# A change to a kernel

A Trainium2 kernel in raw Bass for eight cores. Each change is traced through the code before it is run; then its result is given, and at the end why.

## The inputs

From the reference program:

~~~python
D_MODEL = 2048
BATCH = 1
SEQ = 512
DEPTH = 1
HEAD_DIM = 128
N_Q_HEADS = 8
N_KV_HEADS = 2
GQA_GROUP = N_Q_HEADS // N_KV_HEADS
ATTN_WIDTH = N_Q_HEADS * HEAD_DIM
KV_WIDTH = N_KV_HEADS * HEAD_DIM
WINDOW = 128
BLOCK = 128
N_BUCKETS = 32
MAX_DISTANCE = 128
HY_WIDTH = D_MODEL - ATTN_WIDTH
HY_ORDER = 2
SHORT_CONV = 3
POS_BANDS = 16
POS_EMB = 1 + 2 * POS_BANDS
FILTER_HIDDEN = 64
FAST_DECAY_PCT = 0.3
SLOW_DECAY_PCT = 1.5
DECAY_TARGET = 1e-2
MIX_WIDTH = ATTN_WIDTH + HY_WIDTH
IN_COLS = ATTN_WIDTH + 2 * KV_WIDTH + (HY_ORDER + 1) * HY_WIDTH
NORM_GROUP = 128
N_KEYS = 128
N_EXPERTS = N_KEYS * N_KEYS
PEER_HEADS = 8
PEER_QDIM = 256
PEER_QHALF = PEER_QDIM // 2
PEER_TOPK = 16
PEER_CHUNK = 128
NEG = -1e30
kernel_name = "hymba_swa_hyena_peer_deepnorm"
_drawn_inputs = setup_inputs
def setup_inputs(seed: int = 0) -> dict:
    key = jax.random.key(seed)
    ks = iter(jax.random.split(key, 40))
    beta = (8.0 * DEPTH) ** (-0.25)
    def nrm(shape, scale):
        return jax.random.normal(next(ks), shape, jnp.float32) * scale
    L = DEPTH
    return {
        "x": nrm((BATCH, SEQ, D_MODEL), 1.0),
        "ln0_g": 1.0 + nrm((D_MODEL,), 0.02),
        "ln0_b": nrm((D_MODEL,), 0.02),
        "rel_bias": nrm((N_BUCKETS, N_Q_HEADS), 0.5),
        "w_in": nrm((L, D_MODEL, IN_COLS), D_MODEL ** -0.5),
        "sink": nrm((L, N_Q_HEADS), 0.5),
        "conv_w": nrm((L, SHORT_CONV, (HY_ORDER + 1) * HY_WIDTH), 0.6),
        "conv_b": nrm((L, (HY_ORDER + 1) * HY_WIDTH), 0.02),
        "f_w1": nrm((L, POS_EMB, FILTER_HIDDEN), POS_EMB ** -0.5),
        "f_b1": nrm((L, FILTER_HIDDEN), 0.1),
        "f_freq1": 1.0 + nrm((L, FILTER_HIDDEN), 0.1),
        "f_w2": nrm((L, FILTER_HIDDEN, FILTER_HIDDEN), FILTER_HIDDEN ** -0.5),
        "f_b2": nrm((L, FILTER_HIDDEN), 0.1),
        "f_freq2": 1.0 + nrm((L, FILTER_HIDDEN), 0.1),
        "f_w3": nrm((L, FILTER_HIDDEN, HY_ORDER * 2 * HY_WIDTH), FILTER_HIDDEN ** -0.5),
        "hy_bias": nrm((L, HY_ORDER, HY_WIDTH), 0.1),
        "mix_norm_g": 1.0 + nrm((L, MIX_WIDTH), 0.02),
        "w_out": nrm((L, MIX_WIDTH, D_MODEL), beta * MIX_WIDTH ** -0.5),
        "ln1_g": 1.0 + nrm((L, D_MODEL), 0.02),
        "ln1_b": nrm((L, D_MODEL), 0.02),
        "peer_wq": nrm((L, D_MODEL, PEER_HEADS * PEER_QDIM), D_MODEL ** -0.5),
        "peer_subkeys": nrm((L, 2, N_KEYS, PEER_QHALF), PEER_QHALF ** -0.5),
        "peer_u": nrm((L, N_EXPERTS, D_MODEL), D_MODEL ** -0.5),
        "peer_v": nrm((L, N_EXPERTS, D_MODEL), beta),
        "ln2_g": 1.0 + nrm((L, D_MODEL), 0.02),
        "ln2_b": nrm((L, D_MODEL), 0.02),
    }
def setup_inputs(seed=0):
    import zlib
    import numpy as np
    out = dict(_drawn_inputs(seed))
    spreads = {}
    factors = {'sink': 64.0, 'ln2_g': 8.071, 'ln2_b': 7.757}
    for name, (base, spread) in spreads.items():
        noise = np.random.default_rng([zlib.crc32(name.encode()), seed]).standard_normal(out[name].shape)
        drawn = base * np.exp(spread * noise) if base else spread * noise
        out[name] = __import__('jax').numpy.asarray(drawn.astype(out[name].dtype))
    for name, factor in factors.items():
        out[name] = (out[name] * factor).astype(out[name].dtype)
    return out
~~~

## The kernel

This version passes the check below. Parts that the changes do not touch are left out, as marked.

~~~python
import math
from contextlib import ExitStack
import numpy as np
import concourse.bass as bass
from concourse import mybir
F32 = mybir.dt.float32
F32R = mybir.dt.float32r
U32 = mybir.dt.uint32
ALU = mybir.AluOpType
ACT = mybir.ActivationFunctionType
AX_X = mybir.AxisListType.X
CORES = 8
P = 128
D = 2048
T = 512
KC = D // P
TT = T // P
OWN = T // CORES
OWN_AT = 128
WIN = 320
NQ, NKV = 8, 2
PAIRS_Q = NQ // 2
HY = 1024
# ... lines 24 to 27 left out
NFILT = 64
PH, TOPK, NKEYS = 8, 16, 128
PICKS = PH // 2 * TOPK
HALF = 1024
WB = 2 * HALF
RAW = 4
SLOTS = 3
ALPHA = 2.0 ** 0.25
NEG = -1e30
LOWEST = -3.0e38
# ... lines 38 to 41 left out
UNIT = 256
UNITS = 2 * HY // UNIT
KB = 1024
class Scope(ExitStack):
    def __init__(self, nc, at, prefix="", last=False):
        super().__init__()
        self.prefix, self.last = prefix, last
        self.nc, self.at, self.base = nc, int(at), -(-nc.sbuf_base // 64) * 64
    def sb(self, name, shape, dt=F32):
        tile = self.nc.alloc_sbuf_tensor_at(self.prefix + name, shape, dt, offset=self.base + self.at)
        self.at += -(-4 * math.prod(shape[1:]) // 64) * 64
        assert self.base + self.at <= self.nc.sbuf_usable_end, name
        return tile
    def ps(self, name, shape):
        return self.enter_context(self.nc.psum_tensor(self.prefix + name, shape, F32))
    def sem(self, name):
        sem = self.enter_context(self.nc.semaphore(self.prefix + name))
        if not self.last:
            self.callback(self.nc.sync.sem_clear, sem)
        return sem
class Chain:
    def __init__(self, engine, sem):
        self.engine, self.sem, self.links = engine, sem, 0
# ... lines 65 to 74 left out
    def __init__(self, s, name, raw, raw_landed, weights, split, n_blocks):
        self.raw, self.raw_landed, self.weights, self.split, self.n = raw, raw_landed, weights, split, n_blocks
        self.places = split.shape[1]
        self.hi_ready = s.sem(f"{name}_hi_ready")
        self.lo_ready = [s.sem(f"{name}_lo_ready{i}") for i in range(2)]
        self.block_done = s.sem(f"{name}_block_done")
# ... lines 81 to 97 left out
    def low(self, engine, i):
        if i < 2 * self.n:
            engine.wait_ge(self.hi_ready, i + 1)
            engine.tensor_tensor(self.part(i, 1), self.raw[:, i % RAW, :], self.part(i, 0).bitcast(F32), ALU.subtract
                                 ).then_inc(self.lo_ready[i % 2], 1)
    def wait_block(self, pe, n):
        for half in range(2):
            pe.wait_ge(self.lo_ready[half], n + 1)
class GroupNorm:
    def __init__(self, s, small, name, groups, ready):
        n = groups * OWN
        self.ready = ready
        self.squares = small.sb(f"{name}_squares", [P, n])
        self.rms = small.sb(f"{name}_rms", [P, n])
        self.eps = small.sb(f"{name}_eps", [P, 1])
        self.eps_set = s.sem(f"{name}_eps_set")
        self.mixed = s.sem(f"{name}_mixed")
        self.squared = s.sem(f"{name}_squared")
        self.summed = s.sem(f"{name}_summed")
        self.rooted = s.sem(f"{name}_rms_ready")
    def set_eps(self, dve):
        dve.memset(self.eps[:, :], 1e-6).then_inc(self.eps_set, 1)
# ... lines 120 to 127 left out
    def root(self, act, sums, i):
# ... lines 129 to 133 left out
        act.activation(self.rms[:, :], sums, ACT.Sqrt, bias=self.eps[:, :], scale=1.0 / P).then_inc(self.rooted, 1)
# ... lines 135 to 138 left out
class RowNorm:
    def __init__(self, s, small, name, rows):
        self.rows = rows
        self.stats = small.sb(f"{name}_stats", [P, 4, 6])
        self.mv = small.sb(f"{name}_meanvar", [P, 2])
        self.std = small.sb(f"{name}_std", [P, 1])
        self.rstd = small.sb(f"{name}_rstd", [P, 1])
        self.shift = small.sb(f"{name}_shift", [P, 1])
        self.eps = small.sb(f"{name}_eps", [P, 1])
        self.eps_set = s.sem(f"{name}_eps_set")
# ... lines 149 to 156 stand in the diff
        n = self.rows
        dve.bn_aggr(self.mv[0:n, :], self.stats[0:n, :, :]).then_inc(self.var_ready, 1)
    def root(self, act):
        n = self.rows
        act.wait_ge(self.eps_set, 1)
        act.wait_ge(self.var_ready, 1)
        act.activation(self.std[0:n, :], self.mv[0:n, 1:2], ACT.Sqrt, bias=self.eps[0:n, :]).then_inc(self.std_ready, 1)
    def scale(self, dve, link):
# ... lines 165 to 167 left out
        dve.tensor_scalar(self.shift[0:n, :], self.mv[0:n, 0:1], self.rstd[0:n, :], -1.0, ALU.mult, ALU.mult
                          ).then_inc(self.ready, 1)
# ... lines 170 to 206 left out
def opening_stage(nc, early_at, prelude_at, w_at, a, xs, y_norm, consts, hidden, hidden_parts, bias, bias_landed, rcol, g_stored, w):
    with Scope(nc, early_at) as early, Scope(nc, prelude_at) as pre, Scope(nc, w_at) as s:
        X0 = early.sb("h0", [P, TT, D])
# ... lines 210 to 213 left out
        rows = pre.sb("bias_rows_sb", [NQ, 512])
# ... lines 215 to 217 left out
        cols = pre.sb("filter_cols", [P, 4])
# ... lines 219 to 228 left out
        s.at = w_at + 4 * 2 * SLOTS * WB
        G = s.sb("spectrum_piece", [P, 2, 2, 2, UNIT])
# ... lines 231 to 237 left out
        mv = s.sb("norm0_meanvar", [P, TT, 2])
        std = s.sb("norm0_std", [P, TT])
        rstd = s.sb("norm0_rstd", [P, TT])
        shift = s.sb("norm0_shift", [P, TT])
        eps = s.sb("norm0_eps", [P, 1])
# ... lines 243 to 250 left out
        w3_landed = [s.sem(f"w3_landed{p}") for p in range(UNITS // 2)]
# ... lines 252 to 262 left out
        reduced = s.sem("sin_arg_ready")
# ... lines 264 to 270 stand in the diff
        scaled = s.sem("norm0_scale_ready")
        normed = s.sem("norm0_rows_ready")
        turned = s.sem("norm0_bank_turned")
        y_ready = s.sem("norm0_gained")
# ... lines 275 to 288 left out
        TASKS = opening_tasks()
# ... lines 290 to 296 left out
        def _(sp):
# ... lines 298 to 338 left out
            for u in range(UNITS):
                o, c = unit(u)
                for j in range(2):
# ... lines 342 to 345 left out
                    sp.dma_start(a["spectra"][o, 2 * (c // UNIT) + j], G[:, m % 2, :, :, :]).then_inc(g_stored[m % 2], 16)
                if u in (0, 2):
# ... lines 348 to 350 left out
                    sp.wait_ge(decayed, TT * (2 * i - 2))
# ... lines 352 to 361 stand in the diff
            for task, i in TASKS:
# ... lines 363 to 611 left out
    after = {("hy", 0): [("values", 0), ("queries", 0)], ("hy", 1): [("scores", 0)], ("hy", 4): [("queries", 1)],
             ("hy", 10): [("x2_side", 0), ("attn_squares", 0)], ("hy", 11): [("attn_norm", 0)],
             ("hy", 13): [("x2_side", 1)]}
# ... lines 615 to 620 left out
    for n, (kind, i) in enumerate(block_order()):
# ... lines 622 to 626 left out
def projection_stage(nc, at, w, xs, own, mixT, consts, bias, bias_landed, a, v_tok, x1_tok, x2,
                     rcol, gain, g_stored, hidden_at, bias_at, halves_at, attn_halves, conv_ahead):
    with Scope(nc, at) as s, Scope(nc, hidden_at) as dead, Scope(nc, bias_at) as after_bias, \
# ... lines 630 to 655 left out
        nm = s.sb("neg_max", [P, 1])
# ... lines 657 to 662 stand in the diff
        T_ps = s.ps("turned_probs", [P, 512])
# ... lines 664 to 668 left out
        norm = GroupNorm(s, after_bias, "attn_norm", NQ, attn_normed)
# ... lines 670 to 686 left out
        turned = s.sem("probs_turned")
# ... lines 688 to 690 left out
        centre = s.sem("conv_centre_ready")
# ... lines 692 to 697 stand in the diff
        N_TABLES = 7
        ORDER, TASKS = block_order(), projection_tasks()
        own_seg = OWN_AT // SEG
# ... lines 701 to 705 left out
        def _(sp):
            sp.dma_start(taps[:, :, :], a["conv_w"]).then_inc(tables, 16)
            sp.dma_start(tap_bias[:, :], a["conv_b"]).then_inc(tables, 16)
            sp.dma_start(key_mask[:, :], a["key_mask"].partition_broadcast(P)).then_inc(tables, 16)
            sp.dma_start(seam[:, :], a["seam"].partition_broadcast(P)).then_inc(tables, 16)
# ... lines 711 to 724 left out
        def _(pe):
            def wide_block(n, kind, i):
# ... lines 727 to 732 left out
                cols = T if kind == "hy" else WIN
                out = acc[:, b % BANKS, 0:cols]
                for k in range(KC):
                    rows = slice(k * P, (k + 1) * P)
                    hi, lo = w.block(n)[:, 0, rows], w.block(n)[:, 1, rows]
                    pe.matmul(out, hi, xs[:, 0, k, 0:cols], start=k == 0, stop=False)
# ... lines 739 to 744 stand in the diff
                if kind == "q" and i == 0:
# ... lines 746 to 751 left out
                for x in range(4):
# ... lines 753 to 758 stand in the diff
                        mm = pe.matmul(own_acc[:, :], both, lo, start=False, stop=last)
                    else:
                        at = slice(OWN_AT - 1, OWN_AT - 1 + SIDE)
# ... lines 762 to 830 left out
        def _(dve):
            links = Chain(dve, chain)
            def prepare():
                dve.wait_ge(tables, 16 * N_TABLES)
# ... lines 835 to 840 stand in the diff
                NS = NSEG - 1
# ... lines 842 to 850 left out
            def side_taps(b, j):
# ... lines 852 to 865 left out
                dve.tensor_tensor(ends, ends, edges[:, :, :], ALU.add).then_inc(done, 1)
            def x2_convolution():
# ... lines 868 to 873 left out
                for x in (0, 2):
                    links.link(dve.tensor_tensor(side[:, :, :], x2_raw[:, :, x:x + OWN],
                                                 w2[:, :, x:x + 1].to_broadcast([P, HC, OWN]), ALU.mult))
                    links.link(dve.tensor_tensor(x2[:, :, :], x2[:, :, :], side[:, :, :], ALU.add))
# ... lines 878 to 883 stand in the diff
                if task == "block":
# ... lines 885 to 890 stand in the diff
                    for b in range(2):
                        dve.wait_ge(g_stored[b], 16 * UNITS)
                    for g, bank in enumerate((T_ps, S_ps)):
                        dve.tensor_copy(vtok[:, g, 0:2, :].rearrange("p x c -> p (x c)"), bank[:, 0:2 * P])
                        last = dve.tensor_copy(vtok[0:OWN, g, 2, :], bank[0:OWN, 2 * P:3 * P])
                    last.then_inc(v_ready, 1)
                elif task == "scores":
                    dve.wait_ge(scored, i + 1)
                    dve.scalar_tensor_tensor(sc[:, :], S_ps[:, 0:WIN], SCALE, bias[:, i, :], ALU.mult,
                                             ALU.add).then_inc(scores_read, 1)
# ... lines 901 to 921 left out
# ... lines 922 to 933 stand in the diff
                    kind, n = ORDER[i]
                    act.wait_ge(w.block_done, i + 1)
                    if kind == "kv":
                        act.activation(kv[:, n, :], acc[:, n % BANKS, 0:WIN], ACT.Copy).then_inc(kv_kept, 1)
                    elif kind == "hy":
                        if n >= RING:
                            act.wait_ge(conv_turned, n - RING + 1)
                        act.activation(conv[:, n % RING, :], acc[:, big_index(kind, n) % BANKS, :], ACT.Identity,
                                       scale=taps[:, n, 1:2], bias=tap_bias[:, n:n + 1]).then_inc(centre, 1)
# ... lines 943 to 996 left out
class LongConvs:
    PIECES = [(c, j) for c in range(HY // UNIT) for j in range(2)]
    NP = len(PIECES)
# ... lines 1000 to 1006 left out
    def __init__(self, s, work, dft, idft, G, Y, acc, z_tok, x1_tok, dft_landed, g_landed):
        self.dft, self.idft, self.G, self.Y, self.acc = dft, idft, G, Y, acc
        self.z_tok, self.x1_tok, self.dft_landed, self.g_landed = z_tok, x1_tok, dft_landed, g_landed
        self.even = work.sb("input_even", [P, 2, 2, UNIT])
        self.prod = work.sb("products", [P, 4, 2, 2, UNIT])
        self.im_part = work.sb("imaginary_part", [P, 4, 2, UNIT])
        self.idft_landed = s.sem("idft_landed")
        self.u_ready = s.sem("input_pieces_ready")
        self.even_kept = s.sem("input_even_kept")
        self.folded = s.sem("input_sums_ready")
        self.im_by_im = s.sem("imaginary_by_imaginary_ready")
        self.multiplied = s.sem("spectra_multiplied")
        self.re_ready = s.sem("real_products_ready")
        self.im_ready = s.sem("imaginary_products_ready")
        self.y_ready = s.sem("output_spectrum_ready")
        self.convolved = s.sem("convolved")
        self.gated = s.sem("convolution_gated")
# ... lines 1024 to 1075 left out
        G, prod, im_part = self.G[:, m % 4], self.prod[:, m % 4], self.im_part[:, m % 4]
# ... lines 1077 to 1105 left out
        first, second = prod[:, :, 0, :], prod[:, :, 1, :]
        engine.tensor_tensor(self.Y[:, c, j, :, 0, :], first, second, ALU.add)
        engine.tensor_tensor(self.Y[:, c, j, :, 1, :], first, second, ALU.subtract).then_inc(self.y_ready, 1)
class Mixing:
    OUT_BANK = 2
    BACK_BANKS = (2, 6)
    def __init__(self, s, small, z_small, normed_small, convs, w, acc, mixT, x2, attn_halves, consts, gain):
        self.convs, self.w, self.acc, self.mixT, self.x2 = convs, w, acc, mixT, x2
        self.attn_halves, self.consts, self.gain = attn_halves, consts, gain
        self.z2 = z_small.sb("own_convolved", [OWN, 2, 512])
        self.mix = normed_small.sb("mix_twice", [P, HC, 2, OWN])
        self.landed = [s.sem(f"w_out_landed{k}") for k in range(HC)]
        self.back_ready = s.sem("own_back_ready")
        self.kept = s.sem("own_back_kept")
        self.turned = s.sem("own_back_turned")
        self.mix_ready = s.sem("hyena_mix_ready")
        self.norm = GroupNorm(s, small, "hyena_norm", 4, self.mix_ready)
        self.product_done = s.sem("out_rows_done")
        self.out_ready = s.sem("out_ready")
# ... lines 1125 to 1144 left out
    def out(self, q):
        return self.acc[:, self.OUT_BANK + q, :]
# ... lines 1147 to 1170 left out
    def product(self, pe, k, quarters=range(4)):
        if k == 0:
            pe.wait_ge(self.mix_ready, 1)
        pe.wait_ge(self.landed[k], 16)
        for q in quarters:
            mm = self.rows_product(pe, k, q)
        if q == 3:
            mm.then_inc(self.product_done, 1)
# ... lines 1179 to 1181 left out
    def last_products(self, pe):
        pe.wait_ge(self.mix_ready, 2)
        for q in range(4):
            for k in range(HC // 2, HC):
                if q == 0:
                    pe.wait_ge(self.landed[k], 16)
# ... lines 1188 to 1204 stand in the diff
        self.hT_ready = s.sem("h1_turned_gained")
        self.hi_ready = s.sem("h1_turned_hi_ready")
        self.lo_ready = s.sem("h1_turned_lo_ready")
# ... lines 1208 to 1281 stand in the diff
        keep_clock(pe, self.acc[:, 1, :], self.consts["ones"], 15)
        for q in range(4):
# ... lines 1284 to 1294 stand in the diff
        NH = self.NH
        self.acc, self.mixing, self.second, self.consts = acc, mixing, second, consts
        self.w, self.w_raw, self.w_hi, self.w_lo = w, w_raw, w_hi, w_lo
        self.S = small.sb("key_scores", [P, NH, 2, NKEYS])
        self.best = small.sb("best", [P, NH, 2, TOPK])
        self.best_i = small.sb("best_i", [P, NH, 2, TOPK], U32)
        self.best_f = small.sb("best_f", [P, NH, 2, TOPK])
        self.cand = small.sb("candidates", [P, TOPK * TOPK])
        self.top = small.sb("top", [P, NH, TOPK])
        self.top_i = small.sb("top_i", [P, NH, TOPK], U32)
        self.part_i = small.sb("part_i", [P, 2, TOPK], U32)
        self.part_f = small.sb("part_f", [P, 2, TOPK])
        self.rows = small.sb("picked_rows", [P, 2, TOPK])
        self.minus_max = small.sb("minus_max", [P, NH])
        self.total = small.sb("softmax_total", [P, NH])
        self.gates = small.sb("gates", [P, PICKS])
        self.picks = small.sb("picks", [P, PICKS], U32)
        self.rows_q = more.sb("query_rows", [P, 512])
        self.q = more.sb("queries", [P, 4, OWN])
        self.keysT = more.sb("subkeysT", [P, 2, NKEYS])
        self.iota16 = more.sb("iota16", [P, TOPK])
        self.same = more.sb("same", [P, 2, TOPK, TOPK])
        self.landed = s.sem("subkeys_landed")
        self.w_landed = [s.sem(f"wq_landed{n}") for n in range(16)]
        self.split_hi = s.sem("wq_hi_ready")
        self.split_lo = [s.sem(f"wq_lo_ready{i}") for i in range(2)]
        self.kept = s.sem("query_rows_kept")
        self.used = s.sem("wq_chunks_used")
        self.q_turned = s.sem("queries_turned_ready")
        self.q_ready = s.sem("queries_ready")
        self.scored = s.sem("keys_scored")
        self.scores_kept = s.sem("scores_kept")
        self.chain = s.sem("routing_chain")
        self.topped = s.sem("softmax_max_ready")
        self.exps = s.sem("softmax_exp_ready")
        self.picked = s.sem("picks_ready")
    def load(self, sp, a):
        sp.dma_start(self.keysT[:, :, :], a["subkeysT"].rearrange("s d k -> d s k")).then_inc(self.landed, 16)
        sp.dma_start(self.iota16[:, :], a["iota16"].partition_broadcast(P)).then_inc(self.landed, 16)
    def split_high(self, act, j):
        act.wait_ge(self.w_landed[j], 16)
        act.wait_ge(self.mixing.product_done, j + 1)
        act.activation(self.w_hi[:, j, :], self.w_raw[:, j, :], ACT.Copy).then_inc(self.split_hi, 1)
    def split_low(self, engine, j):
        engine.wait_ge(self.split_hi, j + 1)
# ... lines 1340 to 1346 stand in the diff
            pe.wait_ge(self.second.lo_ready, j + 1)
            for x in range(4):
                k, at = 4 * j + x, slice(x * 512, (x + 1) * 512)
                both = self.second.hT_split[:, k, :, :].rearrange("p h t -> p (h t)")
# ... lines 1351 to 1353 left out
    def chunk(self, pe, g):
        for j in range(4):
            n = 4 * g + j
            pe.wait_ge(self.w_landed[n], 16)
            for x in range(4):
                mm = pe.matmul(self.acc[0:OWN, Mixing.OUT_BANK + g, :], self.second.hT[:, 4 * j + x, :],
                               self.w[n][:, x, :], start=j == 0 and x == 0, stop=j == 3 and x == 3)
        return mm
# ... lines 1362 to 1367 stand in the diff
            for b in range(4):
                out, cols = acc[:, 6 + g % 2, b * OWN:(b + 1) * OWN], slice(b * P, (b + 1) * P)
# ... lines 1370 to 1379 left out
            for e in range(2):
                for side in range(2):
# ... lines 1382 to 1387 stand in the diff
            act.wait_ge(self.used, g + 1)
# ... lines 1389 to 1391 left out
            act.activation(self.rows_q[0:n, :], acc[0:n, Mixing.OUT_BANK + g, :], ACT.Copy).then_inc(self.kept, 1)
# ... lines 1393 to 1395 left out
            act.activation(self.q[:, :, :].rearrange("p b t -> p (b t)"), acc[:, 6 + g % 2, 0:4 * OWN], ACT.Copy
                           ).then_inc(self.q_ready, 1)
# ... lines 1398 to 1403 stand in the diff
                       bias=self.minus_max[:, g:g + 1], accum_out=self.total[:, g:g + 1]).then_inc(self.exps, 1)
    @staticmethod
    def top16(dve, link, values, out_v, out_i):
        n = range(len(values))
        for x in n:
            last = dve.max(out_v[x][:, 0:8], values[x])
# ... lines 1410 to 1465 left out
        self.ring, self.acc, self.h1, self.routing, self.consts = ring, acc, h1, routing, consts
        self.out = late.sb("expert_sums", [P, 2, D])
        self.X = late.sb("last_rows", [P, D // 2])
        self.gain = late.sb("norm2_gain", [P, D // 2])
        self.bias = late.sb("norm2_bias", [P, D // 2])
# ... lines 1471 to 1478 left out
        self.mv = small.sb("norm2_half_meanvar", [P, 2])
        self.both = small.sb("norm2_meanvar", [P, 3])
        self.std = small.sb("norm2_std", [P, 2])
        self.rstd = small.sb("norm2_rstd", [P, 1])
        self.eps = small.sb("norm2_eps", [P, 1])
# ... lines 1484 to 1493 left out
        self.params_landed = s.sem("norm2_params_landed")
# ... lines 1495 to 1499 left out
        self.gained = s.sem("norm2_gained")
        self.ready = s.sem("norm2_ready")
    def place(self, n):
        return self.ring[n % len(self.ring)]
# ... lines 1504 to 1527 left out
        rows = self.routing.rows
# ... lines 1529 to 1544 left out
        at = slice(g * TOPK, (g + 1) * TOPK)
# ... lines 1546 to 1576 left out
        half = q // 2
# ... lines 1578 to 1596 left out
    def load_params(self, sp, a):
        for tile, name in ((self.gain, "ln2_g"), (self.bias, "ln2_b")):
            for half in range(2):
                sp.dma_start(tile[half * OWN:(half + 1) * OWN, :],
                             a[name][half * D // 2:(half + 1) * D // 2].partition_broadcast(OWN)
                             ).then_inc(self.params_landed, 16)
    def set_halves(self, dve, link):
        ident, fold = self.consts["ident"], self.consts["fold"]
# ... lines 1605 to 1652 left out
def mixing_and_experts_stage(nc, at, a, v_tok, x1_tok, x2, mixT, gain, attn_halves, consts, dft, G, dft_landed,
                             g_landed, stored):
    with Scope(nc, 0, last=True) as s, ExitStack() as scopes:
        def place(name):
            return scopes.enter_context(Scope(nc, at[name]))
        acc = s.ps("mixing_acc", [P, 8, 512])
        idft = place("idft").sb("idft", [P, TT, T])
        Y = place("Y").sb("output_spectrum", [P, HY // UNIT, 2, 2, 2, UNIT])
        convs = LongConvs(s, place("work"), dft, idft, G, Y, acc, v_tok, x1_tok, dft_landed, g_landed)
        rows_late = [place("w_out").sb("w_out_rows", [P, 4, D]), place("more_w_out").sb("more_w_out_rows", [P, 2, D])]
        w_out = [rows_late[0][:, k, :] for k in range(4)] + [rows_late[1][:, k, :] for k in range(2)]
        w_out += [place(name).sb(f"w_out_rows_{name}", [P, D])[:, :] for name in ("x1", "dft")]
        mid = place("x1_end")
        mixing = Mixing(s, mid, mid, place("bias"), convs, w_out, acc, mixT, x2, attn_halves, consts, gain)
        late = place("work")
        hT = late.sb("h1_turned", [P, KC, OWN])
# ... lines 1669 to 1683 stand in the diff
        wq[8:8] = [in_v[:, :, i, :] for i in range(2)]
        wq_lo = place("Y").sb("wq_lo", [P, 4, WB], F32R)
        wq_hi = place("w_out").sb("wq_hi", [P, 4, WB], F32R)
        small = place("mixT")
# ... lines 1688 to 1694 stand in the diff
        block = s.enter_context(nc.Block())
        @block.sync
        def _(sp):
            def load_w_out(*ks):
                for k in ks:
                    sp.dma_start(w_out[k], a["w_out"][k]).then_inc(mixing.landed[k], 16)
            def load_wq(*ns):
                for n in ns:
                    sp.dma_start(wq[n], a["peer_wq"][n].rearrange("p (x c) -> p x c", x=4)).then_inc(routing.w_landed[n], 16)
            for m in (2, 3):
                convs.load_spectrum(sp, a["spectra"], m)
            sp.dma_start(idft[:, :, :], a["idft"]).then_inc(convs.idft_landed, 16)
            for m in range(4, 2 * LongConvs.NP):
# ... lines 1708 to 1714 stand in the diff
            sp.wait_ge(convs.u_ready, 2 * LongConvs.NP)
# ... lines 1716 to 1731 stand in the diff
            experts.load_params(sp, a)
            experts.store(sp, a["out"], stored)
        @block.tensor
        def _(pe):
            for step, (kind, i) in enumerate(LongConvs.STEPS):
# ... lines 1737 to 1740 left out
                if (kind, i) == ("piece", 14):
                    mixing.norm.sums(pe, mixing.sums(0), consts["ones"], 0)
            mixing.attention(pe)
# ... lines 1744 to 1754 stand in the diff
            experts.fold(pe)
            experts.halves_of_rows(pe)
        @block.scalar
        def _(act):
# ... lines 1759 to 1773 left out
            act.wait_ge(routing.used, Routing.NH)
            act.wait_ge(second.h1_ready, 4)
# ... lines 1776 to 1782 left out
        def _(dve):
            link = Chain(dve, chain).link
            for kind, i in LongConvs.READS:
# ... lines 1786 to 1792 stand in the diff
            dve.wait_ge(convs.y_ready, 2 * LongConvs.NP - 1)
# ... lines 1794 to 1802 stand in the diff
                routing.pick(dve, link, g)
# ... lines 1804 to 1809 left out
        @block.gpsimd
# ... lines 1811 to 1819 stand in the diff
    at = {}
    with Scope(nc, 0) as s:
        consts = {name: s.sb(f"{name}_sb", [P, P]) for name in ("ident", "ones", "fold")}
# ... lines 1823 to 1829 left out
        gain = s.sb("group_gain", [P, KC])
        at["bias"] = s.at
        bias = s.sb("attention_bias", [P, PAIRS_Q, WIN])
# ... lines 1833 to 1838 left out
        xs = s.sb("h0T_split", [P, 2, KC, T], F32R)
# ... lines 1840 to 1861 left out
        G = s.sb("filter_spectrum", [P, 4, 2, 2, UNIT])
    with Scope(nc, at["w"]) as s:
        in_w = s.sb("in_w_split", [P, SLOTS, 2, WB], F32R)
    with Scope(nc, 0, last=True) as whole:
# ... lines 1866 to 1932 left out
    w_out = i["w_out"][0]
    attn_out = by_slices(w_out).reshape(4, 4, P, 2, HALF)[:, 0:2].reshape(8, P, 2, HALF)
    places = {"out": attn_out, "kv": columns[NQ:hy_at], "hy": columns[hy_at:hy_at + 2 * HC], "q": own[0:8], "x2": own[8:16]}
    wq = i["peer_wq"][0].reshape(D, 2, PH // 2, 2 * P).transpose(0, 2, 1, 3).reshape(D, D)
# ... lines 1937 to 1951 left out
def build_program(shapes):
# ... lines 1953 to 1959 stand in the diff
# ... lines 1960 to 1970 left out
~~~

## The check

Each version is built for the chip and then run in the instruction-level simulator with its race detector on. The run must end, and the outputs must be finite and agree with the reference within bounds. A version can fail by a data race, a semaphore race, a deadlock, NaN or inf, wrong values, a read of memory that it has not written, or a refusal by the build. The simulator fills memory that was never written with NaN and refuses most reads of bytes that still belong to an earlier tile.

## Change 1, to the kernel above

~~~diff
--- before.py
+++ after.py
@@ -149,8 +149,8 @@
         self.var_ready = s.sem(f"{name}_var_ready")
         self.std_ready = s.sem(f"{name}_std_ready")
         self.ready = s.sem(f"{name}_scale_ready")
-    def set_eps(self, dve):
-        dve.memset(self.eps[:, :], 1e-5).then_inc(self.eps_set, 1)
+    def set_eps(self, dve, eps):
+        dve.memset(self.eps[:, :], eps).then_inc(self.eps_set, 1)
     def quarter(self, dve, q, values):
         return dve.bn_stats(self.stats[0:self.rows, q, :], values)
     def variance(self, dve):
@@ -264,7 +264,6 @@
         sines = s.sem("sines_ready")
         rows_sb = s.sem("bias_rows_masked")
         rows_out = s.sem("bias_rows_stored")
-        own_stored = s.sem("own_rows_stored")
         eps_set = s.sem("norm0_eps_set")
         var_ready = s.sem("norm0_var_ready")
         std_ready = s.sem("norm0_std_ready")
@@ -352,10 +351,6 @@
                     load_decay(i)
                 if u == 3:
                     load_bias()
-                if u == UNITS // 2:
-                    sp.wait_ge(normed, 4 * (OWN_AT // P + 1))
-                    sp.dma_start(a["h0_dram"], X0[0:OWN, OWN_AT // P, :]).then_inc(own_stored, 16)
-            sp.wait_ge(own_stored, 16)
         @block.tensor
         def _(pe):
             pe.wait_ge(landed, 16 * N_NET)
@@ -657,6 +652,7 @@
         den = s.sb("denominator", [P, 1])
         es = s.sb("exp_sink", [P, 1])
         rden = s.sb("reciprocal_den", [P, 1])
+        ident_r = s.sb("ident_rounded", [P, P], F32R)
         acc = s.ps("in_acc", [P, BANKS, 512])
         own_acc = s.ps("own_acc", [P, 512])
         S_ps = s.ps("scores", [P, 512])
@@ -692,6 +688,7 @@
         done = s.sem("conv_done")
         conv_turned = s.sem("conv_turned_ready")
         kept = s.sem("conv_kept")
+        ident_ready = s.sem("ident_rounded_ready")
         block = s.enter_context(nc.Block())
         SCALE = 1.0 / math.sqrt(P)
         TILES = [(0, P), (P, P), (2 * P, WIN - 2 * P)]
@@ -739,6 +736,13 @@
                     pe.matmul(out, hi, xs[:, 1, k, 0:cols], start=False, stop=False)
                     mm = pe.matmul(out, lo, xs[:, 0, k, 0:cols], start=False, stop=k == KC - 1)
                 mm.then_inc(w.block_done, 1)
+            def own_rows(q):
+                if q == 0:
+                    pe.wait_ge(ident_ready, 1)
+                for x in range(4):
+                    for h in range(2):
+                        pe.matmul(own_acc[0:OWN, x * P:(x + 1) * P], xs[:, h, 4 * q + x, OWN_AT:OWN_AT + OWN],
+                                  ident_r[:, :], start=False, stop=False)
             def own_block(n, kind, i):
                 n_parts = 2 if kind == "out" else 4
                 j = i % n_parts
@@ -753,6 +757,8 @@
                     k, cols = 4 * j + x, slice(x * 512, (x + 1) * 512)
                     hi, lo = w.block(n)[:, 0, cols], w.block(n)[:, 1, cols]
                     first, last = k == 0, k == 4 * n_parts - 1
+                    if kind == "out" and last:
+                        own_rows(i // n_parts)
                     if kind != "x2":
                         both = (own if kind == "q" else mixA)[:, k, :, :].rearrange("p h t -> p (h t)")
                         pe.matmul(own_acc[:, :], both, hi, start=first, stop=False)
@@ -835,6 +841,7 @@
                 dve.wait_ge(bias_landed, 32)
                 gates, gate_bias = taps[:, HC:3 * HC, :], tap_bias[:, HC:3 * HC]
                 norms = rcol[:, :, :].rearrange("p o c -> p (o c)")
+                dve.tensor_scalar(gain[:, :], gain[:, :], 1.0 / ALPHA, None, ALU.mult)
                 dve.tensor_tensor(gate_bias, gate_bias, norms, ALU.mult)
                 links.link(dve.tensor_tensor(gates, gates, norms.unsqueeze(2).to_broadcast([P, 2 * HC, 3]), ALU.mult))
                 seams = seam[:, :].unsqueeze(1)
@@ -878,6 +885,7 @@
                 dve.tensor_tensor(x2[:, :, :], x2[:, :, :],
                                   tap_bias[:, NC:3 * HC].unsqueeze(2).to_broadcast([P, HC, OWN]), ALU.add)
             for n in range(2, SLOTS):
+                w.low(dve, 2 * n)
                 w.low(dve, 2 * n + 1)
             prepare()
             for task, i in TASKS:
@@ -885,6 +893,7 @@
                     kind, n = ORDER[i]
                     if kind == "hy":
                         side_taps(big_index(kind, n), n)
+                    w.low(dve, 2 * (i + SLOTS))
                     w.low(dve, 2 * (i + SLOTS) + 1)
                 elif task == "values":
                     dve.wait_ge(v_turned, 1)
@@ -922,12 +931,11 @@
         def _(pool):
             for h in range(2):
                 pool.tensor_copy(own[:, :, h, :], xs[:, h, :, OWN_AT:OWN_AT + OWN].bitcast(F32)).then_inc(own_ready, 1)
-            for n in range(2, len(ORDER)):
-                w.low(pool, 2 * n)
         @block.scalar
         def _(act):
             for n in range(2, SLOTS):
                 w.high(act, n)
+            act.activation(ident_r[:, :], consts["ident"][:, :], ACT.Copy).then_inc(ident_ready, 1)
             act.wait_ge(tables_ready, 1)
             for task, i in TASKS:
                 if task == "block":
@@ -1188,17 +1196,14 @@
                 mm = self.rows_product(pe, k, q)
             mm.then_inc(self.out_ready, 1)
 class SecondNorm:
-    def __init__(self, s, small, mixing, acc, h1, hT, hT_split, h0_own, g0, b0, gain, bias, consts):
-        self.mixing, self.acc, self.h1, self.hT, self.hT_split, self.consts = mixing, acc, h1, hT, hT_split, consts
+    ROW_BANKS = (3, 4, 5, 7)
+    def __init__(self, s, small, mixing, acc, x1, h1, hT, hT_split, consts):
+        self.mixing, self.acc, self.x1, self.h1 = mixing, acc, x1, h1
+        self.hT, self.hT_split, self.consts = hT, hT_split, consts
         self.cols = small.sb("norm1_cols", [P, 2, KC])
-        self.h0_own, self.g0, self.b0, self.gain, self.bias = h0_own, g0, b0, gain, bias
         self.norm = RowNorm(s, small, "norm1", P)
-        self.h0_landed = s.sem("h0_landed")
-        self.h0_gained = [s.sem(f"h0_gained{half}") for half in range(2)]
-        self.params_landed = s.sem("norm1_params_landed")
-        self.added = s.sem("residual_added")
         self.centred = s.sem("norm1_centred")
-        self.gained = s.sem("norm1_gained")
+        self.rows_ready = s.sem("h1_rows_ready")
         self.h1_ready = s.sem("h1_ready")
         self.turned = s.sem("h1_turned")
         self.cols_landed = s.sem("norm1_cols_landed")
@@ -1208,74 +1213,45 @@
     @staticmethod
     def at(q):
         return slice(q * 512, (q + 1) * 512)
-    def load_residual(self, sp, a):
-        for e in range(2):
-            sp.dma_start(self.h0_own[e * OWN:(e + 1) * OWN, :], a["h0_dram"]).then_inc(self.h0_landed, 16)
-        sp.dma_start(self.g0[:, :], a["ln0_g"].partition_broadcast(P)).then_inc(self.h0_landed, 16)
-        sp.dma_start(self.b0[:, :], a["ln0_b"].partition_broadcast(P)).then_inc(self.h0_landed, 16)
+    def turn_bank(self, q):
+        return self.acc[:, (6 + q) % 8, :]
+    def load_params(self, sp, a):
         sp.dma_start(self.cols[:, :, :], a["ln1_cols"]).then_inc(self.cols_landed, 16)
-    def load_params(self, sp, a):
-        sp.dma_start(self.gain[:, :], a["ln1_g"].partition_broadcast(P)).then_inc(self.params_landed, 16)
-        sp.dma_start(self.bias[:, :], a["ln1_b"].partition_broadcast(P)).then_inc(self.params_landed, 16)
-    def residual(self, engine, half):
-        engine.wait_ge(self.h0_landed, 64)
-        ready = self.h0_gained[half]
-        for x in range(2):
-            part = self.h0_own[:, self.at(2 * half + x)]
-            engine.tensor_tensor(part, part, self.g0[:, self.at(2 * half + x)], ALU.mult).then_inc(ready, 1)
-        for x in range(2):
-            part = self.h0_own[:, self.at(2 * half + x)]
-            engine.wait_ge(ready, x + 1)
-            engine.tensor_tensor(part, part, self.b0[:, self.at(2 * half + x)], ALU.add).then_inc(ready, 1)
     def vector_first(self, dve, link, between):
         for q in range(4):
             between(q)
-            dve.wait_ge(self.h0_gained[q // 2], 4)
             dve.wait_ge(self.mixing.out_ready, q + 1)
-            dve.scalar_tensor_tensor(self.h1[:, self.at(q)], self.h0_own[:, self.at(q)], ALPHA,
-                                     self.mixing.out(q), ALU.mult, ALU.add).then_inc(self.added, 1)
-            dve.wait_ge(self.added, q + 1)
-            last = self.norm.quarter(dve, q, self.h1[:, self.at(q)])
+            last = self.norm.quarter(dve, q, self.mixing.out(q))
         link(last)
         self.norm.variance(dve)
         dve.wait_ge(self.norm.std_ready, 1)
         link(dve.reciprocal(self.norm.rstd[:, :], self.norm.std[:, :]))
-    def centre(self, dve, q):
-        part = self.h1[:, self.at(q)]
-        dve.tensor_scalar(part, part, self.norm.mv[:, 0:1], self.norm.rstd[:, :], ALU.subtract, ALU.mult
-                          ).then_inc(self.centred, 1)
+        for q in range(4):
+            dve.tensor_scalar(self.x1[:, self.at(q)], self.mixing.out(q)[0:OWN, :], self.norm.mv[0:OWN, 0:1],
+                              self.norm.rstd[0:OWN, :], ALU.subtract, ALU.mult).then_inc(self.centred, 1)
+    def gain(self, dve, q):
+        dve.wait_ge(self.turned, q + 1)
+        for x in range(4):
+            k = 4 * q + x
+            last = dve.tensor_scalar(self.hT[:, k, :], self.turn_bank(q)[:, x * OWN:(x + 1) * OWN],
+                                     self.cols[:, 0, k:k + 1], self.cols[:, 1, k:k + 1], ALU.mult, ALU.add)
+        last.then_inc(self.hT_ready, 1)
     def low(self, dve, q):
         ks = slice(4 * q, 4 * q + 4)
         dve.wait_ge(self.hi_ready, q + 1)
         dve.tensor_tensor(self.hT_split[:, ks, 1, :], self.hT[:, ks, :], self.hT_split[:, ks, 0, :].bitcast(F32),
                           ALU.subtract).then_inc(self.lo_ready, 1)
     def vector_second(self, dve):
+        dve.wait_ge(self.cols_landed, 16)
         for q in range(4):
-            self.centre(dve, q)
-        dve.wait_ge(self.turned, 4)
-        for q in range(4):
-            self.low(dve, q)
-        dve.wait_ge(self.params_landed, 32)
-        for q in range(5):
-            if q < 4:
-                part = self.h1[:, self.at(q)]
-                dve.tensor_tensor(part, part, self.gain[:, self.at(q)], ALU.mult).then_inc(self.gained, 1)
+            self.gain(dve, q)
             if q >= 1:
-                part = self.h1[:, self.at(q - 1)]
-                dve.wait_ge(self.gained, q)
-                dve.tensor_tensor(part, part, self.bias[:, self.at(q - 1)], ALU.add).then_inc(self.h1_ready, 1)
-        dve.wait_ge(self.h1_ready, 4)
+                self.low(dve, q - 1)
+        self.low(dve, 3)
     def scalar(self, act):
         self.norm.root(act)
-        act.wait_ge(self.cols_landed, 16)
         for q in range(4):
             ks = slice(4 * q, 4 * q + 4)
-            act.wait_ge(self.turned, q + 1)
-            for x in range(4):
-                k = 4 * q + x
-                last = act.activation(self.hT[:, k, :], self.acc[:, (6 + q) % 8, x * OWN:(x + 1) * OWN], ACT.Identity,
-                                      scale=self.cols[:, 0, k:k + 1], bias=self.cols[:, 1, k:k + 1])
-            last.then_inc(self.hT_ready, 1)
             act.wait_ge(self.hT_ready, q + 1)
             act.activation(self.hT_split[:, ks, 0, :], self.hT[:, ks, :], ACT.Copy).then_inc(self.hi_ready, 1)
     def turn(self, pe):
@@ -1284,11 +1260,22 @@
             pe.wait_ge(self.centred, q + 1)
             for k in range(4):
                 c = (4 * q + k) * P
-                mm = pe.transpose(self.acc[:, (6 + q) % 8, k * OWN:(k + 1) * OWN], self.h1[0:OWN, c:c + P],
+                mm = pe.transpose(self.turn_bank(q)[:, k * OWN:(k + 1) * OWN], self.x1[:, c:c + P],
                                   self.consts["ident"][0:OWN, 0:OWN])
             mm.then_inc(self.turned, 1)
-        pe.wait_ge(self.added, 4)
         keep_clock(pe, self.mixing.out(3), self.consts["ones"], 5)
+    def rows(self, pe):
+        for q in range(4):
+            for x in range(4):
+                k = 4 * q + x
+                out = self.acc[:, self.ROW_BANKS[q], x * P:(x + 1) * P]
+                pe.transpose(out[0:OWN, :], self.hT[:, k, :], self.consts["ident"][:, :])
+                mm = pe.matmul(out[OWN:P, :], self.hT[:, k, :], self.consts["ident"][:, :], start=True, stop=True)
+            mm.then_inc(self.rows_ready, 1)
+    def keep_rows(self, act):
+        for q in range(4):
+            act.wait_ge(self.rows_ready, q + 1)
+            act.activation(self.h1[:, self.at(q)], self.acc[:, self.ROW_BANKS[q], :], ACT.Copy).then_inc(self.h1_ready, 1)
 class Routing:
     NH = PH // 2
     def __init__(self, s, small, more, acc, mixing, second, w, w_raw, w_hi, w_lo, consts):
@@ -1340,7 +1327,7 @@
         engine.tensor_tensor(self.w_lo[:, j, :], self.w_raw[:, j, :], self.w_hi[:, j, :].bitcast(F32), ALU.subtract
                              ).then_inc(self.split_lo[j // 2], 1)
     def first_chunk(self, pe):
-        pe.wait_ge(self.second.added, 4)
+        pe.wait_ge(self.second.centred, 4)
         out = self.acc[:, Mixing.OUT_BANK, :]
         for j in range(4):
             pe.wait_ge(self.split_lo[j // 2], j % 2 + 1)
@@ -1362,6 +1349,8 @@
     def tensor(self, pe):
         acc = self.acc
         for g in range(self.NH):
+            if g >= 1:
+                pe.wait_ge(self.second.h1_ready, min(g, 3) if g < 3 else 4)
             mm = self.first_chunk(pe) if g == 0 else self.chunk(pe, g)
             mm.then_inc(self.used, 1)
             pe.wait_ge(self.kept, g + 1)
@@ -1382,6 +1371,8 @@
                     mm = pe.matmul(acc[e * OWN:(e + 1) * OWN, g % 2, side * NKEYS:(side + 1) * NKEYS],
                                    self.q[:, 2 * e + side, :], self.keysT[:, side, :], start=True, stop=True)
             mm.then_inc(self.scored, 1)
+            if g == 0:
+                self.second.rows(pe)
     def scalar(self, act):
         acc = self.acc
         for g in range(self.NH):
@@ -1398,6 +1389,8 @@
             act.wait_ge(self.scored, g + 1)
             act.activation(self.S[:, g, :, :].rearrange("p s k -> p (s k)"), acc[:, g % 2, 0:2 * NKEYS], ACT.Copy
                            ).then_inc(self.scores_kept, 1)
+            if g == 0:
+                self.second.keep_rows(act)
     def exponentials(self, act, g):
         act.wait_ge(self.topped, g + 1)
         act.activation(self.gates[:, g * TOPK:(g + 1) * TOPK], self.top[:, g, :], ACT.Exp,
@@ -1669,15 +1662,13 @@
         hT_split = place("x1").sb("h1_turned_split", [P, KC, 2, OWN], F32R)
         late.at = at["work"] + 8 * KB
         h1 = late.sb("h1", [P, D])
-        h0_own, norm1_gain, norm1_bias = (late.sb(name, [P, D]) for name in ("h0_own", "norm1_gain", "norm1_bias"))
-        early = place("work")
-        norm0_gain, norm0_bias = (early.sb(name, [P, D]) for name in ("norm0_gain", "norm0_bias"))
-        second = SecondNorm(s, mid, mixing, acc, h1, hT, hT_split, h0_own, norm0_gain, norm0_bias, norm1_gain,
-                            norm1_bias, consts)
+        rows_2, rows_3, spare = (late.sb(name, [P, D]) for name in ("expert_rows_2", "expert_rows_3", "wq_in_work"))
+        x1 = place("G").sb("h1_centred", [OWN, D])
+        second = SecondNorm(s, mid, mixing, acc, x1, h1, hT, hT_split, consts)
         in_G, in_Y, in_w_out = (place(name).sb(f"wq_in_{name}", [P, n, WB])
                                 for name, n in (("G", 2), ("Y", 4), ("w_out", 4)))
         wq = [in_Y[:, i, :] for i in range(4)]
-        wq += [place("idft").sb("wq_in_idft", [P, WB])[:, :], w_out[4], w_out[5], w_out[7]]
+        wq += [spare[:, :], w_out[4], w_out[5], w_out[7]]
         wq += [tile[:, i, :] for tile in (in_G, in_w_out) for i in range(tile.shape[1])]
         wq = [block.rearrange("p (x c) -> p x c", x=4) for block in wq]
         in_v = place("v").sb("wq_in_v", [P, 4, 2, 512])
@@ -1688,7 +1679,7 @@
         routing = Routing(s, small, place("attn_halves"), acc, mixing, second, wq, in_Y, wq_hi, wq_lo, consts)
         two = place("x1").sb("expert_rows_x1", [P, 2, D])
         three = place("more_w_out").sb("expert_rows_w_out", [P, 3, D])
-        ring = [two[:, 0, :], two[:, 1, :], h0_own, norm1_gain, norm1_bias, place("idft").sb("expert_rows_idft", [P, D])]
+        ring = [two[:, 0, :], two[:, 1, :], rows_2, rows_3, place("idft").sb("expert_rows_idft", [P, D]), spare]
         ring += [three[:, i, :] for i in range(3)]
         experts = Experts(s, place("G"), small, ring, acc, h1, routing, consts)
         chain = s.sem("late_chain")
@@ -1708,7 +1699,10 @@
                 convs.load_spectrum(sp, a["spectra"], m)
                 if m < 10:
                     load_w_out(m - 4)
+                if m == 11:
+                    load_wq(4)
             sp.wait_ge(convs.gated, 16)
+            second.load_params(sp, a)
             load_w_out(6)
             sp.wait_ge(convs.u_ready, LongConvs.NP + 4)
             load_wq(8)
@@ -1716,16 +1710,14 @@
             load_w_out(7)
             load_wq(9)
             sp.wait_ge(convs.multiplied, 2 * LongConvs.NP)
-            load_wq(10)
-            sp.wait_ge(convs.y_ready, 2 * LongConvs.NP)
-            second.load_residual(sp, a)
+            load_wq(11)
             sp.wait_ge(mixing.back_ready, 2)
-            load_wq(0, 1, 2, 3, 11)
-            second.load_params(sp, a)
+            load_wq(0, 1, 2, 3)
             routing.load(sp, a)
-            load_wq(4)
             sp.wait_ge(mixing.out_ready, 4)
             load_wq(5, 6, 7)
+            sp.wait_ge(second.turned, 4)
+            load_wq(10)
             sp.wait_ge(routing.used, 1)
             load_wq(12, 13, 14, 15)
             sp.wait_ge(routing.used, Routing.NH)
@@ -1744,11 +1736,12 @@
             mixing.product(pe, 0)
             mixing.product(pe, 1)
             mixing.back(pe, 1)
-            mixing.product(pe, 2)
+            mixing.product(pe, 2, (0,))
             mixing.turn(pe, 1)
-            mixing.product(pe, 3, (0,))
+            mixing.product(pe, 2, (1,))
             mixing.norm.sums(pe, mixing.sums(1), consts["ones"], 1)
-            mixing.product(pe, 3, (1, 2, 3))
+            mixing.product(pe, 2, (2, 3))
+            mixing.product(pe, 3)
             mixing.last_products(pe)
             second.turn(pe)
             routing.tensor(pe)
@@ -1786,7 +1779,7 @@
                 (convs.multiply if kind == "piece" else convs.gate)(dve, i)
                 if (kind, i) == ("piece", 12):
                     mixing.norm.set_eps(dve)
-                    second.norm.set_eps(dve)
+                    second.norm.set_eps(dve, 1e-5 / ALPHA ** 2)
                     mixing.gate(dve, 0)
                 if (kind, i) == ("piece", 13):
                     mixing.normalise(dve, link, 0)
@@ -1794,9 +1787,9 @@
             convs.combine(dve, 2 * LongConvs.NP - 1)
             mixing.gate(dve, 1)
             mixing.normalise(dve, link, 1)
-            second.residual(dve, 0)
-            second.vector_first(dve, link, lambda q: q in (1, 2) and routing.split_low(dve, q - 1))
+            second.vector_first(dve, link, lambda q: q < 3 and routing.split_low(dve, q + 1))
             second.vector_second(dve)
+            dve.wait_ge(second.h1_ready, 4)
             experts.set_halves(dve, link)
             dots = iter(range(PICKS))
             for g, n_dots in ((0, 8), (1, 16), (2, 16), (3, 24)):
@@ -1811,9 +1804,7 @@
         def _(pool):
             for m in range(2 * LongConvs.NP - 1):
                 convs.combine(pool, m)
-            second.residual(pool, 1)
-            for j in (2, 3):
-                routing.split_low(pool, j)
+            routing.split_low(pool, 0)
             for n in range(Experts.LAST):
                 experts.gather(pool, a, n)
 def build(nc, a):
@@ -1953,7 +1944,6 @@
     nc = bass.Bass("TRN2", target_bir_lowering=False)
     a = {k: nc.dram_tensor(k, shape, F32, kind="ExternalInput").ap() for k, shape in shapes.items()}
     a["out"] = nc.dram_tensor("out", (OWN, D), F32, kind="ExternalOutput").ap()
-    a["h0_dram"] = nc.dram_tensor("h0_dram", (OWN, D), F32).ap()
     a["bias_rows"] = nc.dram_tensor("bias_rows", (NQ, OWN, 512), F32).ap()
     a["spectra"] = nc.dram_tensor("spectra", (2, LongConvs.NP, P, 2, 2, UNIT), F32).ap()
     build(nc, a)
~~~

### Trace

1. The hunks, in diff order.
 - `RowNorm.set_eps` takes a value.
 - Opening: `own_stored` and the store to `h0_dram` go.
 - Projection: `ident_r` (512 bytes per partition, F32R) and `ident_ready` are new. `own_rows` adds matmuls into `own_acc[0:OWN]`. `gain` is scaled by 1/ALPHA. Even-index `w.low` moves from pool to DVE.
 - `SecondNorm`: the residual, gain and bias passes go. `x1` is [64, D] in G. DVE's `gain` reads the turn banks 6, 7, 0, 1. `rows` and `keep_rows` use banks 3, 4, 5, 7.
 - `Routing`: `first_chunk` waits on `centred`; new `h1_ready` waits appear for g >= 1.
 - Placement: wq 4 and ring slots 4 and 5 move. The loads of wq 4, 10 and 11 move.
 - PE product order changes. `split_low` is redistributed: pool takes j = 0, DVE takes j = 1, 2, 3.

2. Is the algebra right? The row before was ALPHA*h0 + mix. Now it is h0 + mix/ALPHA, with `gain` divided by ALPHA and eps equal to `1e-5 / ALPHA ** 2`. Layer norm gives the same rows. For `kind == "out"`, `n_parts` is 2, so blocks i = 0..7 give q = 0..3, and k reaches 7 at j = 1, x = 3. `own_rows(q)` takes chunks 4q..4q+3, which are columns q*512 to q*512+511. Both h parts are summed. It runs between `first` (k = 0) and the final matmul, with start false, onto columns whose bits the k = 0 matmul has set. The output is 64 by 128 inside one bank. The arithmetic holds, provided the left-out fold adds rows 64..127 to rows 0..63 and `xs` still stands at the out blocks; those lines are left out.

3. Who writes `ident_r`? ACT does, before its tasks, and increments `ident_ready`; PE waits for 1 at q = 0. The `gain` scaling precedes later operations on the same DVE queue that carry completion increments. The load of `gain` and its later readers are left out.

4. Can the moved `w.low` calls meet the wrong wait? Index 2n increments `lo_ready[0]` and 2n+1 increments `lo_ready[1]`. DVE now issues both: n = 2 first, then i + 3 for each block task. Each semaphore has one engine as its source in this stage, and `i < 2 * self.n` ends the run. The even wait on `hi_ready` comes before the odd one, so no new cycle appears.

5. Are the second norm's banks kept apart? `bn_stats` reads bank 2+q after `out_ready >= q+1`, while PE has moved on to the next bank. `x1` is written from the same banks, with `centred` reaching 4. PE's wait for `centred >= 4` at q = 3 precedes `keep_clock` on bank 5 and `first_chunk` on bank 2, which replaces the removed `added` wait. `gain(q)` waits for `turned >= q+1`. `first_chunk` at j = 3 waits for `lo_ready >= 4`, which follows all DVE reads of 6, 7, 0 and 1. These are closed.

6. `rows` writes banks 3, 4, 5, 7 after g = 0 is scored. At g = 1 the chunk overwrites bank 3 after `h1_ready >= 1`. Its query transposes go to bank 7, which `keep_rows` reads last; does `h1_ready >= 1` suffice? PE also waits for `kept >= 2`, and ACT issues that copy after all of `keep_rows`. The Trainium skill's PSUM page calls the ScalarE queue strict FIFO, and each increment fires on completion, so the read is over. g = 2 waits for 2 (bank 4) and g = 3 for 4 (bank 5). The matmul to `out[OWN:P]` touches the two upper quadrants only.

7. Memory moves. `h1_centred` takes 8 KiB, the bytes of wq 10 (`in_G[0]`), and wq 10 is loaded after `turned >= 4`. wq 11 is the other 8 KiB of G, loaded after `multiplied` is full. `spare` lies at work + 32 to 40 KiB; the convolution tiles use 4 + 16 + 8 = 28 KiB, so the early load of wq 4 misses them. Ring slot 5 still holds wq 4's bytes, as before.

8. Now `split_low`. Its body is
 `engine.wait_ge(self.split_hi, j + 1)`, then a subtraction with `.then_inc(self.split_lo[j // 2], 1)`.
 The reader has `pe.wait_ge(self.split_lo[j // 2], j % 2 + 1)`.
 Before the change, `q in (1, 2)` with q-1 put j = 0 and 1 on DVE, and pool had 2 and 3. Each semaphore then had one in-order source, so a value of 1 meant the even block was ready.
 After it, pool runs `routing.split_low(pool, 0)`, which increments `split_lo[0]`. DVE runs q = 0, 1, 2, giving j = 1, 2, 3: j = 1 increments `split_lo[0]`, while 2 and 3 increment `split_lo[1]`.

9. Does anything order pool's increment before DVE's? DVE's j = 1 waits for `split_hi >= 2`, which ACT raises. Pool's j = 0 waits for `split_hi >= 1` and comes after its `combine` calls. Neither waits for the other. PE at j = 0 needs `split_lo[0] >= 1`. Either increment meets that.

10. Do PE's other waits cover it? `centred >= 4` comes from DVE after `split_low(1)`, so DVE's increment has already happened. `second.lo_ready >= 1` is also DVE's. `split_hi` does not speak for pool's subtraction. With pool late, the count stands at 1 from DVE alone and PE may read `w_lo[:, 0, :]` unwritten by pool. The wait at j = 1 needs 2 and covers both, but it comes after j = 0's wait. For j = 2, 3, `split_lo[1]` has DVE alone and is sound.

11. Weighing: banks close on printed lines, ring slots and scaling as far as the printed lines go. `split_lo[0]` has two unordered sources and a wait for 1 that DVE's increment alone meets, on every schedule. The unordered read of `w_lo[:, 0, :]` is the consequence of the same fault, and pool probably finishes in time in practice. The forecast is a semaphore race reported at `split_lo[0]`.

Verdict before the run: it fails with a semaphore race (chance of passing: 6 in 100).

### Result

The version failed with a data race.

~~~text
RaceCondition: Single-core race (core 0)
READ(wq_lo_4077) without proper synchronization with prior op WRITE(wq_lo_4077) which is Pool instruction #110, but this READ is only synchronized with Pool instructions through #109.
Prior Instruction I-5837 :  PL TensorTensor out=[dt.float32r@wq_lo_4077_set:[[8192, 128], [1, 2048]]] in=[dt.float32@wq_in_Y_4074_set:[[8192, 128], [1, 2048]], dt.float32@wq_hi_4078_set:[[8192, 128], [1, 2048]]] op=AluOpType.subtract  update:S[wq_lo_ready0]++1
Current Instruction I-4548 :  PE Matmult out=[dt.float32@mixing_acc_set+1024:[[4096, 128], [1, 512]]] in=[dt.float32r@wq_lo_4077_set:[[8192, 128], [1, 512]], dt.float32r@h1_turned_split_4060_set:[[2048, 128], [1, 128]]] start_tensor_calc=False stop_tensor_calc=False tile_size=(128, 128) tile_position=(0, 0) 
~~~

## Trying a fix

Steps 8 to 10 found this fault. Pool instruction #110 is `split_low(pool, 0)`, with `update:S[wq_lo_ready0]++1`; the PE Matmult reads `wq_lo_4077` ordered only through #109. Each `split_lo` semaphore needs one source: Pool's for j = 0, DVE's for j = 1 to 3.

~~~diff
--- before.py
+++ after.py
@@ -1326,10 +1326,10 @@
         engine.wait_ge(self.split_hi, j + 1)
         engine.tensor_tensor(self.w_lo[:, j, :], self.w_raw[:, j, :], self.w_hi[:, j, :].bitcast(F32), ALU.subtract
-                             ).then_inc(self.split_lo[j // 2], 1)
+                             ).then_inc(self.split_lo[min(j, 1)], 1)
     def first_chunk(self, pe):
         pe.wait_ge(self.second.centred, 4)
         out = self.acc[:, Mixing.OUT_BANK, :]
         for j in range(4):
-            pe.wait_ge(self.split_lo[j // 2], j % 2 + 1)
+            pe.wait_ge(self.split_lo[min(j, 1)], max(j, 1))
             pe.wait_ge(self.second.lo_ready, j + 1)
             for x in range(4):
~~~

`split_lo[0]` now counts only Pool's j = 0, so a wait for 1 covers that write. `split_lo[1]` counts DVE's j = 1, 2, 3 in order, and PE waits for 1, 2, 3. No semaphore, byte or new dependency is added; DVE's splits precede `centred`, so no cycle appears. The remaining risk is a second fault hidden behind this one in the moved loads or banks, or a left-out user of `split_lo`, which seems unlikely. Chance of passing: 84 in 100.

The patched version passed the check.

The run confirms that one source per count orders PE behind Pool's subtraction; the patched version was not run on a chip. The patch cures the fault with the same two semaphores and keeps the whole change, Pool's share of the split included. The try's words that no new dependency is added are too strong: at j = 0 PE is now held until Pool's subtraction is done, which the faulty wait did not ensure. Nor does every such count need one source, as the try has it: a wait for 2 on the shared `split_lo[0]` before j = 0 would also have covered Pool's write. That no left-out line uses `split_lo` was a guess, marked as unlikely to fail. The printed lines show no other place to mend.

## Why change 1 failed

The deciding rule comes from the code and the message: a count shared by two unordered engines does not show that one of them has finished while the other's increments alone can meet the wait. Before the change, blocks 0 and 1 both came from DVE's in-order queue and blocks 2 and 3 from Pool's, so each value of a count named one block.

On a chip the fault is real: the Trainium skill's overview page says that engines run in parallel and synchronise only through semaphores. A late Pool would give PE stale bytes in `w_lo[:, 0, :]`. Not run on a chip.

The trace in hindsight. The cause was found in steps 8 to 10; the label was wrong. Step 11 says "The forecast is a semaphore race reported at `split_lo[0]`" and calls the unordered read of `w_lo[:, 0, :]` only a consequence. It gave no ground for expecting the count to be reported instead of the memory access. Step 10 had already set down the data race: DVE's increment alone can meet PE's wait for 1, so no order reaches Pool's write. The option for two accesses to one memory that nothing orders fitted that finding directly.

Step 11's phrase "on every schedule" describes the wait, and holds for it, since `centred >= 4` already shows DVE's increment. Stale data needs Pool to be late, which the step allows when it says that pool probably finishes in time.

Step 7 says ring slot 5 "still holds wq 4's bytes, as before". Before the change slot 5 and wq 4 shared the `idft` place; now both are `spare`, and the `idft` place is ring slot 4. The pairing holds, in a new place.

To carry over. When one producer of a counted semaphore moves to another engine, check whether a wait for less than the full count can be met by the other engine alone; where the waiter is already ordered behind that engine's increment, as PE is here by `centred >= 4`, name the unordered read of the moved producer's buffer as the likely report.
